# A change to a kernel

A Trainium2 kernel in raw Bass. Each change is traced through the code before it is run; then its result is given, and at the end why.

## The inputs

From the reference program:

~~~python
D_MODEL = 1024
BATCH = 1
SEQ = 256
DEPTH = 2
N_MIXERS = 4
D_FF = 2816
NORM_EPS = 1e-6
GN_EPS = 1e-5
ROPE_THETA = 10000.0
Q_BLOCK = 128
NEG_INF = -1e30
A_HEADS = 16
A_HEAD_DIM = 64
A_PATTERNS = ((128, 1), (512, 4), (2048, 16))
A_GROUPS = len(A_PATTERNS)
A_WIDTH = A_GROUPS * A_HEADS * A_HEAD_DIM
B_HEADS = 16
B_NOPE = 64
B_ROPE = 32
B_QK = B_NOPE + B_ROPE
B_VDIM = 64
B_Q_RANK = 384
B_KV_RANK = 256
C_HEADS = 8
C_KDIM = 128
C_VDIM = 256
C_CHUNK = 128
D_WIDTH = 1024
D_BLOCKS = 4
D_BLOCK = D_WIDTH // D_BLOCKS
D_CONV = 4
LRU_C = 8.0
f32 = jnp.float32
CTX_LEN = 256
GRID_W = 64
MLP_HIDDEN = 4 * D_MODEL
N_MOD = 6
NEG_INF_2 = -1e30
ATTN_HEADS = 16
ATTN_KV_HEADS = 4
ATTN_GROUP = ATTN_HEADS // ATTN_KV_HEADS
HEAD_DIM = D_MODEL // ATTN_HEADS
WINDOW = 128
ATTN_BLOCK = 128
ROPE_BASE = 10000.0
ROPE_AXIS_DIM = HEAD_DIM // 2
ROPE_FREQS = ROPE_AXIS_DIM // 2
GLA_HEADS = 4
GLA_KEY_DIM = D_MODEL // 2
GLA_VAL_DIM = D_MODEL
GLA_DK = GLA_KEY_DIM // GLA_HEADS
def setup_inputs(seed=0):
    out = dict(first_inputs(seed))
    for name, value in second_inputs(seed + 1).items():
        if name != "x":
            out[name + "_2"] = value
    return out
def setup_inputs(seed=0):
    import zlib
    import numpy as np
    out = dict(_drawn_inputs(seed))
    spreads = {}
    factors = {'a_q_gain': 5.801,
     'a_k_gain': 6.342,
     'b_q_a_gain': 6.968,
     'b_kv_a_gain': 3.906,
     'b_q_gain': 7.056,
     'b_k_gain': 6.516,
     'g_pre_mix_2': 5.454,
     'g_post_mix_2': 28.539,
     'g_pre_mlp_2': 23.847,
     'g_post_mlp_2': 31.843,
     'attn_sink_2': 8.0,
     'gla_gate_bias_2': 4.216,
     'gla_g_norm_2': 56.04}
    for name, (base, spread) in spreads.items():
        noise = np.random.default_rng([zlib.crc32(name.encode()), seed]).standard_normal(out[name].shape)
        drawn = base * np.exp(spread * noise) if base else spread * noise
        out[name] = jnp.asarray(drawn.astype(out[name].dtype))
    for name, factor in factors.items():
        out[name] = (out[name] * factor).astype(out[name].dtype)
    return out
~~~

## The kernel

This version passes the check below. Parts that the changes do not touch are left out, as marked.

~~~python
import math
import numpy as np
import concourse.bass as bass
import concourse.mybir as mybir
from concourse.alu_op_type import AluOpType as ALU
F32 = mybir.dt.float32
F32R = mybir.dt.float32r
I32 = mybir.dt.int32
ACT = mybir.ActivationFunctionType
AX = mybir.AxisListType.X
D = 1024
KT = 8
# ... lines 13 to 24 left out
MASK_A = 0
# ... lines 26 to 28 left out
AX_S = 1792
SEL = 1920
# ... lines 31 to 37 stand in the diff
    for tb in range(2):
        t = tb * 128 + p
        n = 128 * (tb + 1)
        s = np.arange(n)[None, :]
# ... lines 42 to 49 stand in the diff
        c[:, MASK_C + tb * 512 + 256:MASK_C + tb * 512 + 512] = np.where(np.abs(t - s) <= 128, 0.0, NEG)
    c[:, IDENT:IDENT + 128] = np.eye(128)
    inv = (np.float32(10000.0) ** (-np.arange(16, dtype=np.float32) * np.float32(2.0) / np.float32(32.0))).astype(np.float32)
    for tb in range(2):
# ... lines 54 to 66 left out
    for at, half in ((0, 32), (32, 16)):
# ... lines 68 to 71 left out
    same = (j // 64) == (i // 64)
    tri = np.concatenate([same & (j <= i), same & (j >= i)], 1).astype(np.int32)
    return c, freq, tri
class Signal:
    def __init__(self, handle, step=1):
        self.handle, self.step, self.n, self.at = handle, step, 0, {}
        self.fresh = set()
    def up(self, key):
        assert key not in self.fresh, key
        self.fresh.add(key)
        self.n += self.step
        self.at[key] = self.n
        return self.handle, self.step
    def name(self, key):
        self.at[key] = self.n
class Idle:
    def then_inc(self, handle, step):
        return self
# ... lines 90 to 96 left out
    def wait_ge(self, signal, key):
        if self.counting:
            return
        value = signal.at[key]
        if self.past.get(signal, 0) < value:
            self.past[signal] = value
            self.e.wait_ge(signal.handle, value)
# ... lines 104 to 110 left out
class Program:
    def __init__(self, nc, A, out):
        self.nc, self.A, self.out = nc, A, out
# ... lines 114 to 117 left out
        self.lin, self.turned, self.summed, self.spread = s["lin"], s["turned"], s["summed"], s["spread"]
        self.scored, self.weighed, self.modded, self.gla_mm = s["scored"], s["weighed"], s["modded"], s["gla_mm"]
        self.hi, self.r_act, self.xh, self.hh, self.silu = s["hi"], s["r_act"], s["xh"], s["hh"], s["silu"]
        self.sq_act, self.evac, self.expd, self.a_step, self.y_act = s["sq_act"], s["evac"], s["expd"], s["a_step"], s["y_act"]
        self.lo, self.r_dve, self.col, self.xl, self.mean = s["lo"], s["r_dve"], s["col"], s["xl"], s["mean"]
        self.diag, self.rstd_, self.gated_, self.prod, self.res = s["diag"], s["rstd"], s["gated"], s["prod"], s["res"]
        self.maxed, self.rotated, self.emptied, self.o_done = s["maxed"], s["rotated"], s["emptied"], s["o_done"]
        self.v_step, self.y_dve, self.mod = s["v_step"], s["y_dve"], s["mod"]
        self.ones, self.sq, self.powd, self.mul, self.hl = s["ones"], s["sq"], s["powd"], s["mul"], s["hl"]
        self.p_step, self.norm, self.res_pool = s["p_step"], s["norm"], s["res_pool"]
        self.ld_x, self.ld_ctx, self.ld_rows, self.ld_ident, self.ld_consts = (s[n] for n in LOADS[:5])
        self.ld_gains, self.ld_pos, self.ld_masks, self.ld_gate, self.store = s["ld_gains"], s["ld_pos"], s["ld_masks"], s["ld_gate"], s["store"]
# ... lines 130 to 143 left out
    def place(self):
        nc = self.nc
        at = (nc.sbuf_base + 63) // 64 * 64
# ... lines 147 to 170 left out
        self.tmp_at = at
        self.TMP = f("TMP", 4096)[:]
# ... lines 173 to 187 stand in the diff
        self.MR = f("MR", 512)[:]
        self.TR = self.small[:, 0:8]
# ... lines 190 to 197 left out
        self.PS = nc.alloc_psum_tensor("PS", [128, 8, 512], F32)
        I = self.CST
        self.ident = I[:, IDENT:IDENT + 128]
        self.phase_views()
    def phase_views(self):
        v, H, X0, X1 = self.view, self.h_at, self.x_at, self.x_at + 16384
        self.stage = [v(base, at, [128, 2048]).rearrange("p (b d) -> p b d", b=2) for base, at in ((X0, 2048), (H, 0))]
        self.rows = v(H, 2048, [128, 384]).rearrange("p (a b) -> p a b", a=3)
# ... lines 206 to 209 left out
        self.aQK = [[v(H, 3072 + 1536 * (2 * i + w), [128, 1536]).rearrange("p (g c) -> p g c", g=3) for w in range(2)] for i in range(2)]
        self.aSM = [v(H, 9216 + 768 * i, [128, 768]) for i in range(2)]
        self.aPT = [v(H, 10752 + 768 * i, [128, 768]) for i in range(2)]
# ... lines 213 to 238 left out
        two = lambda base, at: v(base, at, [128, 1024]).rearrange("p (e t) -> p e t", e=2)
# ... lines 240 to 260 left out
        self.ang_r, self.sn, self.hs = self.ang[:, 224:320], self.ang[:, 320:416], self.ang[:, 416:512]
    def tensor_program(self):
        self.stream, self.parted = [], []
        self.bank, self.bank_of = [[] for _ in range(8)], {}
# ... lines 265 to 323 left out
    def sync_program(self):
        self.start_sp()
        sp, masks = self.sp, {}
        at = [c for c, (src, nk, nn, tag) in enumerate(self.stream) if tag == "grid"][0]
# ... lines 328 to 335 left out
    def load_weights(self, c):
        src, nk, nn, tag = self.stream[c]
# ... lines 338 to 341 left out
    def pe_chunk(self, src, nk, nn, tag=""):
# ... lines 343 to 349 left out
    def act_begin(self, n=1, held=0):
        act = self.act
        for i in range(n):
            self.act_begun += 1
            while self.act_split < len(self.parted) and self.parted[self.act_split] < self.act_begun + AHEAD - (held if i + 1 == n else 0):
                q = self.act_split
                j = self.parted[q]
                _, nk, nn, _ = self.stream[j]
# ... lines 358 to 362 left out
    def dve_begin(self, n=1, held=0):
        dve = self.dve
        for i in range(n):
            self.dve_begun += 1
            while self.dve_split < len(self.parted) and self.parted[self.dve_split] < self.dve_begun + AHEAD - (held if i + 1 == n else 0):
                q = self.dve_split
                j = self.parted[q]
                _, nk, nn, _ = self.stream[j]
# ... lines 371 to 377 left out
    def empties(self, banks, *by):
        for b in banks:
            self.bank[b] = by
    def mm(self, out, l, r, start, stop, skip=False):
        return self.pe.e.matmul(out, l, r, start=start, stop=stop, skip_group_check=skip)
# ... lines 383 to 401 left out
    def pe_linear(self, src, x, b0, T, name, tag="", mid=None):
# ... lines 403 to 406 left out
        for k0 in range(0, nk_all, step):
            nk = min(step, nk_all - k0)
# ... lines 409 to 427 left out
    def pe_tokens(self, src, tag, h, b, at, name, wtag=""):
# ... lines 429 to 431 left out
        for tb in range(2):
# ... lines 433 to 444 left out
        for tb in range(2):
# ... lines 446 to 455 left out
        for tb in range(2):
# ... lines 457 to 462 left out
    def pe_spread(self, tag, h, b):
        pe = self.pe
        dg = self.std[:, 256 * h:256 * h + 256]
        for tb in range(2):
# ... lines 467 to 470 left out
            self.mm(self.PS[:, b, 256 + 128 * tb:384 + 128 * tb], self.ONES, dg[:, o], True, True).then_inc(*self.spread.up((tag, tb)))
    def dve_mean(self, tag, h, ps, summed):
        dve, T = self.dve, self.TR[:, 4 * h:4 * h + 4]
        dve.wait_ge(self.summed, summed)
        dve.e.tensor_scalar(T[:, 2:4], ps, 1.0 / D, EPS, ALU.mult, ALU.add).then_inc(*self.mean.up(tag))
# ... lines 476 to 482 left out
        for tb in range(2):
# ... lines 484 to 488 left out
    def pool_fold(self, SQ, key):
        pool = self.pool
        pool.e.tensor_tensor(SQ[:, 0:2], SQ[:, 0:2], SQ[:, 2:4], ALU.add).then_inc(*self.p_step.up(("fold", key)))
        pool.wait_ge(self.p_step, ("fold", key))
        pool.e.tensor_tensor(SQ[:, 0], SQ[:, 0], SQ[:, 1], ALU.add).then_inc(*self.sq.up(key))
    def tiles(self, t):
        return t.rearrange("p (k t) -> p k t", k=KT)
    def feed_act(self, tag, q, slot, at, ready, free):
# ... lines 497 to 502 left out
        for k in range(4 * q, 4 * q + 4):
            act.e.activation(self.XH[slot][:, k, :], R[:, k, :], ACT.Copy, scale=self.COL[:, at + k:at + k + 1]).then_inc(*self.xh.up((tag, k)))
# ... lines 505 to 524 left out
    def res_dve(self, tag, half, factor):
# ... lines 526 to 528 left out
        dve.e.scalar_tensor_tensor(r, self.PS[:, b0:b0 + 4, 0:256], factor, r, ALU.mult, ALU.add).then_inc(*self.res.up((tag, half)))
# ... lines 530 to 533 left out
    SIZES = [sum(r for _, _, r in group) for group in ROWS]
    def start_sp(self):
        sp, A = self.sp, self.A
        by_tokens = lambda a: a.rearrange("(b p) d -> p b d", p=128)
        sp.e.dma_start(self.CST[:, IDENT:CONST_W], A["const"][:, IDENT:CONST_W]).then_inc(*self.ld_ident.up("ident"))
        sp.e.dma_start(self.stage[1], by_tokens(A["x"][0])).then_inc(*self.ld_x.up("x"))
        for i, group in enumerate(self.ROWS):
            at = 0
            for n, pat, r in group:
                sp.e.dma_start(self.rows[at:at + r, i, :], A[n].rearrange(pat, p=128)).then_inc(*self.ld_rows.up(n))
                at += r
        self.ld_rows.name("rows")
        for c in range(FIRST):
# ... lines 547 to 557 stand in the diff
    def start_pool(self):
        pool = self.pool
# ... lines 560 to 564 left out
    def start_pe(self):
        pe = self.pe
        pe.wait_ge(self.ld_rows, "rows")
        pe.wait_ge(self.ld_ident, "ident")
        for i, n in enumerate(self.SIZES):
            self.tr(self.PS[:, 4 + i, 0:n], self.rows[0:n, i, :], n).then_inc(*self.turned.up(("rows", i)))
# ... lines 571 to 581 left out
    def residual_act(self, h):
        act = self.act
        for k2 in (0, 2):
            act.wait_ge(self.turned, ("residual", h, k2))
            act.e.activation(self.R[:, h, 2 * k2:2 * k2 + 2, :].rearrange("p k t -> p (k t)"), self.PS[:, k2, :], ACT.Copy).then_inc(*self.r_act.up((h, k2)))
# ... lines 587 to 595 left out
    def start_dve(self):
        dve, at = self.dve, 0
        for i, n in enumerate(self.SIZES):
            dve.wait_ge(self.turned, ("rows", i))
# ... lines 600 to 613 left out
        act.e.activation(self.hs, self.ang_r, ACT.Sin, scale=0.5).then_inc(*self.a_step.up("half"))
# ... lines 615 to 626 left out
        hs = self.ang[:, 416:512]
        cs = self.ang[:, 512:608].rearrange("p (b f) -> p b f", b=2)
        self.sn, self.hs, self.ang_r = self.ang[:, 320:416], hs, r
        def chain(key):
            dve.wait_ge(self.v_step, key)
        up = lambda key: self.v_step.up(key)
# ... lines 633 to 730 left out
        nxt, slot, at = self.FEEDS[s]
# ... lines 732 to 742 left out
                act.e.activation(self.tiles(self.TMP[:, 2048:4096])[:, 4 * half:4 * half + 4, :], self.R[:, 1, 4 * half:4 * half + 4, :], ACT.Square).then_inc(*self.sq_act.up(("grid", half)))
# ... lines 744 to 746 left out
        dve, tag, PS = self.dve, f"f{s}", self.PS
# ... lines 748 to 770 left out
        nxt, slot, at = self.FEEDS[s]
# ... lines 772 to 841 left out
    def modulation_pe(self):
        pe, PS = self.pe, self.PS
# ... lines 844 to 851 left out
        before = None
        for l in range(2):
            w = self.A["w_mod_2"][l]
            for n in range(12):
                for k0 in (0, 4):
                    c, wr, _ = self.pe_chunk(w[k0 * 128:k0 * 128 + 512, n * 512:n * 512 + 512], 4, 512, "mod")
# ... lines 858 to 868 left out
                before = (l, n)
# ... lines 870 to 893 left out
    def modulation_dve(self):
        dve = self.dve
        def turn(l, n, b2):
            bm = self.COL[:, 112 + 48 * l + 4 * n:116 + 48 * l + 4 * n].unsqueeze(2).to_broadcast([128, 4, 2])
            dve.wait_ge(self.modded, (l, n))
            dve.e.tensor_tensor(self.MOD[:, l, 4 * n:4 * n + 4, :], self.PS[:, b2, 0:8].rearrange("p (n s) -> p n s", s=2), bm, ALU.add).then_inc(*self.mod.up((l, n, "sum")))
            g = {1: (0, 48, 1.0), 2: (1, 64, 0.0), 4: (2, 80, 1.0), 5: (3, 96, 0.0)}.get(n // 2)
            if n % 2 and g:
# ... lines 902 to 904 left out
                dve.e.scalar_tensor_tensor(self.MA[:, l, a], self.MOD[:, l, 4 * n - 4:4 * n + 4, :], plus, col, ALU.add, ALU.mult).then_inc(*self.mod.up((l, n, "gain")))
            self.mod.name((l, n))
        b2 = yield
        before = None
        for l in range(2):
            for n in range(12):
# ... lines 911 to 914 left out
                before = (l, n)
# ... lines 916 to 929 left out
    def turn_o_act(self, tag, h):
        act = self.act
        for k2 in range(4):
            act.wait_ge(self.turned, (tag, "o", k2))
            act.e.activation(self.XH[h][:, 2 * k2:2 * k2 + 2, :].rearrange("p k t -> p (k t)"), self.PS[:, k2, :], ACT.Copy).then_inc(*self.xh.up((tag, 2 * k2)))
    def turn_o_dve(self, tag, h):
        dve = self.dve
        for k2 in range(4):
            o = slice(2 * k2, 2 * k2 + 2)
# ... lines 939 to 956 left out
            self.feed_dve(nxt, half, 0, at, [(self.res, (tag, half))], self.x_free(nxt))
    def attn_out_pool(self, tag, nxt):
# ... lines 959 to 969 stand in the diff
            b = i % 2
# ... lines 971 to 974 left out
                self.empties([7], (self.mean, "dil"))
# ... lines 976 to 982 stand in the diff
                for tb in range(2):
                    o = pair * 256 + tb * 128
                    m = self.tr(PS[:, b, o:o + 128], QR[kind][:, tb * 256 + pair * 128:tb * 256 + pair * 128 + 128])
# ... lines 986 to 1015 stand in the diff
                    m = self.tr(PS[:, b, i * 128:i * 128 + 128], self.aSM[u][:, (c0 + i) * 128:(c0 + i) * 128 + 128])
                m.then_inc(*self.turned.up(("dil", "p", hs, s, c0)))
# ... lines 1018 to 1033 stand in the diff
            m.then_inc(*self.weighed.up(("dil", hs, s)))
        for hs in range(-1, 4):
            for i in range(10):
                if hs + 1 < 4 and i < 9:
# ... lines 1038 to 1049 stand in the diff
                self.empties([7], (self.o_done, ("dil", hs)))
        self.attn_out_pe("dil", self.aO, (self.o_done, ("dil", 3)), w_out)
    def dilated_act(self):
        act, PS = self.act, self.PS
        nm, den, sq = self.small[:, 34:36], self.small[:, 40:48], self.aT[0]
        squared = None
        def proj(hs, i):
            nonlocal squared
            g, kind = divmod(i, 3)
            b, hb = i % 2, hs % 2
            act.wait_ge(self.lin, ("dil", hs, i))
            if kind == 2:
# ... lines 1062 to 1064 left out
                for tb in range(2):
                    t = act.e.activation(self.aV[hb][:, g, 256 * tb:256 * tb + 256], PS[:, b, 256 * tb:256 * tb + 256], ACT.Copy, scale=self.TR[:, 4 + tb:5 + tb])
# ... lines 1067 to 1072 left out
        def turn(hs, i):
            kind, g = self.DIL_TURN[i]
            act.wait_ge(self.turned, ("dil", kind, hs, g))
            if hs > 1:
                act.wait_ge(self.weighed, ("dil", hs - 2, 7))
# ... lines 1078 to 1084 stand in the diff
            if hs:
# ... lines 1086 to 1098 stand in the diff
                    self.act_begin()
                if hs + 1 < 4 and i in self.DIL_TURN:
# ... lines 1101 to 1110 stand in the diff
                    self.fill_act(0)
        self.attn_out_act("dil", "f1", 16)
    def dilated_dve(self):
        dve, PS = self.dve, self.PS
        ss, rs = self.small[:, 16:24], self.small[:, 24:32]
        mx, nm = self.small[:, 32:34], self.small[:, 34:36]
        den, rd = self.small[:, 40:48], self.small[:, 48:56]
# ... lines 1118 to 1120 left out
        def proj(hs, i):
            if (hs, i) == (0, 0):
                self.dve_mean("dil", 1, PS[:, 7, 256:258], "dil")
            if i % 3 < 2:
                dve.wait_ge(self.sq_act, ("dil", hs, i))
                if self.past_norm:
                    dve.wait_ge(self.norm, self.past_norm)
# ... lines 1128 to 1144 stand in the diff
            g, kind = divmod(i, 3)
            b = i % 2
# ... lines 1147 to 1150 left out
            dve.e.tensor_tensor(h8(XR[kind]), h8(PS[:, b, :]), rs.unsqueeze(2).to_broadcast([128, 8, 64]), ALU.mult).then_inc(*self.emptied.up(("dil", kind, hs, g)))
            dve.wait_ge(self.emptied, ("dil", kind, hs, g))
            dve.e.tensor_tensor(a, x, bc(C, 0, 64), ALU.mult).then_inc(*self.v_step.up(("dil", "cos", hs, i)))
            dve.wait_ge(self.v_step, ("dil", "cos", hs, i))
            dve.wait_ge(self.p_step, ("dil", "sin", hs, i))
            dve.e.tensor_tensor(q, q, a, ALU.add).then_inc(*self.rotated.up(("dil", kind, hs, g)))
        def turn_p(hs, s):
            u = s % 2
            dve.wait_ge(self.turned, ("dil", "p", hs, s, 0))
            if (hs, s) > (0, 1):
                dve.wait_ge(self.weighed, ("dil", hs, s - 2) if s > 1 else ("dil", hs - 1, s + 6))
            b = self.bank_of["dil", "p", hs, s, 0]
            dve.e.tensor_copy(self.aPT[u][:, 0:384], PS[:, b, 0:384]).then_inc(*self.emptied.up(("dil", "p", hs, s)))
        self.past_norm = None
        for hs in range(-1, 4):
            for i in range(10):
# ... lines 1167 to 1178 stand in the diff
                continue
            dve.wait_ge(self.weighed, ("dil", hs, 7))
# ... lines 1181 to 1188 left out
    def dilated_pool(self):
        pool = self.pool
        ss, rs = self.small[:, 16:24], self.small[:, 24:32]
        XR, QR = [self.TMP[:, 512 * i:512 * i + 512] for i in range(2)], [self.TMP[:, 1024 + 512 * i:1536 + 512 * i] for i in range(2)]
        f = lambda t: t.rearrange("p (b h d) -> p b h d", b=2, h=4)
        two = lambda t: t.rearrange("p (b h) -> p b h", b=2)
# ... lines 1195 to 1197 left out
        for hs in range(4):
            for i in range(9):
                g, kind = divmod(i, 3)
# ... lines 1201 to 1210 left out
                pool.e.tensor_scalar(rs, ss, 1.0 / 64, EPS, ALU.mult, ALU.add).then_inc(*self.p_step.up(key("mean")))
# ... lines 1212 to 1214 left out
                pool.e.tensor_tensor(two(rs), two(rs), tr(4), ALU.mult).then_inc(*self.norm.up(("dil", hs, i)))
# ... lines 1216 to 1230 left out
    def latent_pe(self):
        pe, PS = self.pe, self.PS
# ... lines 1233 to 1235 left out
        spare = 1
# ... lines 1237 to 1244 left out
        for _ in range(FILL_LATENTS):
# ... lines 1246 to 1254 left out
        def up(src, kt0, nk, nn, b0, name):
            c, wh, wl = self.pe_chunk(src, nk, nn)
            for tb in range(2):
                xs = slice(tb * 128, tb * 128 + 128)
                for k in range(nk):
                    pe.wait_ge(self.lo, c)
                    pe.wait_ge(self.xl, ("latc", kt0 + k))
                    if k == 0:
                        self.pe_bank(b0 + tb)
                    m = self.mm3(PS[:, b0 + tb, 0:nn], (self.bCH[:, kt0 + k, xs], self.bCL[:, kt0 + k, xs]), (wh[:, k, :], wl[:, k, :]), k == 0, k == nk - 1)
            m.then_inc(*self.lin.up(c))
            self.lin.name(name)
# ... lines 1267 to 1278 left out
        def score(hs, hd):
            b = 4 + hd % 2
            q, k = self.bQK[hs % 2]
            self.pe_bank(b)
            for w in range(2):
                pe.wait_ge(self.evac, ("lat", w, hs, 1))
            for tb in range(2):
                o, n = 128 * tb, 128 + 128 * tb
                m = self.mm(PS[:, b, o:o + n], q[:, hd, tb * 128:tb * 128 + 128], k[:, hd, 0:n], True, True)
            m.then_inc(*self.scored.up(("lat", hs, hd)))
            self.empties([b], (self.maxed, ("lat", hs, hd)))
        def turn_p(hs, hd):
            nonlocal spare
            b = spare = 7 - spare
            pe.wait_ge(self.expd, ("lat", hs, hd))
            self.pe_bank(b)
            for i in range(3):
                m = self.tr(PS[:, b, i * 128:i * 128 + 128], self.bSM[hd % 2][:, i * 128:i * 128 + 128])
            m.then_inc(*self.turned.up(("lat", "p", hs, hd)))
            self.bank_of["lat", "p", hs, hd] = b
            self.empties([b], (self.emptied, ("lat", "p", hs, hd)))
        def pv(hs, hd):
            pe.wait_ge(self.emptied, ("lat", "p", hs, hd))
            pe.wait_ge(self.evac, ("lat", "v", hs))
            if hd == 0:
                self.pe_bank(7)
            for tb in range(2):
                for kb in range(tb + 1):
                    i = tb + kb
                    m = self.mm(PS[:, 7, tb * 256 + hd * 64:tb * 256 + hd * 64 + 64], self.bPT[hd % 2][:, i * 128:i * 128 + 128], self.bV[hs % 2][:, kb, hd, :], kb == 0, kb == tb)
            m.then_inc(*self.weighed.up(("lat", hs, hd)))
        for hs in range(-1, 4):
# ... lines 1311 to 1332 left out
    def latent_act(self):
        act, PS, sm, CQ = self.act, self.PS, self.small, self.bCQ
# ... lines 1335 to 1348 left out
        before = (self.evac, ("lat", "in", 2))
        for tb in range(2):
            for i, (a, z) in enumerate(((0, 384), (384, 640))):
                act.wait_ge(*before)
                act.e.activation(junk[:, 0:z - a], CQ[:, tb, a:z], ACT.Square, accum_out=ss[:, 2 * i + tb:2 * i + tb + 1]).then_inc(*self.sq_act.up(("lat", "c", tb, i)))
                before = (self.sq_act, ("lat", "c", tb, i))
        for tb in range(2):
            act.wait_ge(*before)
            act.e.activation(junk[:, 0:32], CQ[:, tb, 640:672], ACT.Square, accum_out=sskr[:, tb:tb + 1]).then_inc(*self.sq_act.up(("lat", "kr", tb)))
            before = (self.sq_act, ("lat", "kr", tb))
        for _ in range(FILL_LATENTS):
# ... lines 1360 to 1388 left out
        def score(hs, hd):
            u = hd % 2
            SM = self.bSM[u]
            act.wait_ge(self.v_step, ("lat", "neg", hs, hd))
            if hs:
                act.wait_ge(self.v_step, ("lat", "recip", hs - 1))
            for tb in range(2):
                o, n = 128 * tb, 128 + 128 * tb
                t = act.e.activation(SM[:, o:o + n], SM[:, o:o + n], ACT.Exp, bias=nm[:, 2 * u + tb:2 * u + tb + 1], accum_out=den[:, tb * 4 + hd:tb * 4 + hd + 1])
            t.then_inc(*self.expd.up(("lat", hs, hd)))
        self.act_settle()
        for hs in range(-1, 4):
# ... lines 1401 to 1418 left out
    def latent_dve(self):
        dve, PS, sm, CQ = self.dve, self.PS, self.small, self.bCQ
        rs, sskr = sm[:, 20:24], sm[:, 24:26]
        ss8, rs8 = [sm[:, 32:40], sm[:, 128:136]], [sm[:, 40:48], sm[:, 136:144]]
        mx, nm, den, rd = sm[:, 48:52], sm[:, 52:56], sm[:, 56:64], sm[:, 64:72]
# ... lines 1424 to 1433 left out
        for tb in range(2):
# ... lines 1435 to 1437 left out
        for _ in range(FILL_LATENTS):
# ... lines 1439 to 1482 left out
        def score(hs, hd):
            b, u = 4 + hd % 2, hd % 2
            SM = self.bSM[u]
            dve.wait_ge(self.scored, ("lat", hs, hd))
            if (hs, hd) > (0, 1):
                dve.wait_ge(self.turned, ("lat", "p", hs, hd - 2) if hd > 1 else ("lat", "p", hs - 1, hd + 2))
            for tb in range(2):
                o, n = 128 * tb, 128 + 128 * tb
                t = dve.e.tensor_tensor_reduce(SM[:, o:o + n], PS[:, b, o:o + n], self.CST[:, MASK_B + o:MASK_B + o + n], 1.0, -3e38, ALU.add, ALU.max, mx[:, 2 * u + tb:2 * u + tb + 1])
            t.then_inc(*self.maxed.up(("lat", hs, hd)))
            dve.wait_ge(self.maxed, ("lat", hs, hd))
            dve.e.tensor_scalar(nm[:, 2 * u:2 * u + 2], mx[:, 2 * u:2 * u + 2], -1.0, None, ALU.mult).then_inc(*self.v_step.up(("lat", "neg", hs, hd)))
        def turn_p(hs, hd):
            dve.wait_ge(self.turned, ("lat", "p", hs, hd))
            if (hs, hd) > (0, 1):
                dve.wait_ge(self.weighed, ("lat", hs, hd - 2) if hd > 1 else ("lat", hs - 1, hd + 2))
            b = self.bank_of["lat", "p", hs, hd]
            dve.e.tensor_copy(self.bPT[hd % 2], PS[:, b, 0:384]).then_inc(*self.emptied.up(("lat", "p", hs, hd)))
        for hs in range(-1, 4):
# ... lines 1502 to 1564 left out
        for hs in range(4):
# ... lines 1566 to 1609 left out
    def to_y_dve(self, key, half, h, p, lin, before):
        dve = self.dve
        y, _ = self.y_of(half, h)
# ... lines 1613 to 1735 left out
        PS = self.PS
# ... lines 1737 to 1798 left out
        PS = self.PS
# ... lines 1800 to 1820 left out
        per, nb = 4096 // T, 1024 // T
# ... lines 1822 to 1847 left out
        per, nb = 4096 // T, 1024 // T
# ... lines 1849 to 1884 left out
    def mlp_dve(self, l):
        per = 16 if l else 8
        for grp in range(32 // per):
# ... lines 1888 to 1891 left out
            before = lambda half, h: self.y_made(grp == 1, ("mlp", l, grp - 1, half, h))
# ... lines 1893 to 1906 left out
        per, nb = 4096 // T, 1024 // T
# ... lines 1908 to 1933 left out
    def grid_pe(self):
        pe, PS, TMP = self.pe, self.PS, self.TMP
# ... lines 1936 to 1978 left out
        spare = 3
# ... lines 1980 to 1996 left out
        def score(g, i):
            seg, hd, o = self.GRID_STEPS[i]
            pair, j = divmod(hd, 2)
            n = 512 if seg else 256
            rows = slice(64 * j, 64 * j + 64)
            tb = 2 * seg + o
            b = 4 + i % 2
            pe.wait_ge(self.evac, ("grid", "q", g, pair))
            pe.wait_ge(self.emptied, ("grid", "k", 3))
            self.pe_bank(b)
            self.mm(PS[:, b, 0:n], self.cQT[g % 2][rows, pair, tb * 128:tb * 128 + 128], self.cKT[rows, g, 0:n], True, True).then_inc(*self.scored.up(("grid", g, i)))
            self.empties([b], (self.maxed, ("grid", g, i)))
        def turn_p(g, i):
            nonlocal spare
            n = 4 if self.GRID_STEPS[i][0] else 2
            b = spare = self.GRID_SPARE[spare]
            pe.wait_ge(self.expd, ("grid", g, i))
            self.pe_bank(b)
            for k in range(n):
                m = self.tr(PS[:, b, k * 128:k * 128 + 128], self.cSM[i % 2][:, k * 128:k * 128 + 128])
            m.then_inc(*self.turned.up(("grid", "p", g, i)))
            self.bank_of["grid", "p", g, i] = b
            self.empties([b], (self.emptied if i % 2 else self.evac, ("grid", "p", g, i)))
        def pv(g, i):
            seg, hd, o = self.GRID_STEPS[i]
            n = 4 if seg else 2
            pe.wait_ge(self.emptied if i % 2 else self.evac, ("grid", "p", g, i))
            pe.wait_ge(self.evac, ("grid", "in", 5, 1))
            if i % 8 == 0:
                self.pe_bank(7)
            for k in range(n):
                m = self.mm(PS[:, 7, o * 256 + hd * 64:o * 256 + hd * 64 + 64], self.cPT[i % 2][:, k * 128:k * 128 + 128], self.cV[:, k, g * 64:g * 64 + 64], k == 0, k == n - 1)
            m.then_inc(*self.weighed.up(("grid", g, i)))
            if i % 8 == 7:
                self.empties([7], (self.o_done, ("grid", g, seg)))
        for _ in queries(0):
# ... lines 2033 to 2049 left out
    def grid_act(self):
        act, PS, TMP = self.act, self.PS, self.TMP
# ... lines 2052 to 2056 left out
        self.prenorm_act("grid", 1, 0, 0, self.tiles(TMP[:, 0:2048]))
# ... lines 2058 to 2064 left out
        act.e.activation(xr, PS[:, 1, :], ACT.Copy).then_inc(*self.evac.up(("grid", "in", 4, 1)))
        act.wait_ge(self.lin, ("grid", "in", 5))
        for h in range(2):
            act.e.activation(self.cV[:, 2 * h:2 * h + 2, :].rearrange("p b c -> p (b c)"), PS[:, 2 + h, :], ACT.Copy).then_inc(*self.evac.up(("grid", "in", 5, h)))
        self.act_begin()
        def queries(g):
# ... lines 2071 to 2081 left out
            act.e.activation(qf[s][:, 0:2, :].rearrange("p b n -> p (b n)"), PS[:, 0, :], ACT.Copy).then_inc(*self.evac.up(("grid", "in", g, 0)))
            act.wait_ge(self.p_step, ("grid", "turn", g - 1 if g else 4, 1))
            act.e.activation(xr, PS[:, 1, :], ACT.Copy).then_inc(*self.evac.up(("grid", "in", g, 1)))
# ... lines 2085 to 2087 left out
            for pair in range(2):
                act.wait_ge(self.turned, ("grid", "q", g, pair))
                if g > 1:
                    act.wait_ge(self.weighed, ("grid", g - 2, 15))
                act.e.activation(self.cQT[s][:, pair, :], PS[:, self.bank_of["grid", "q", g, pair], :], ACT.Copy).then_inc(*self.evac.up(("grid", "q", g, pair)))
        def score(g, i):
            seg, hd, o = self.GRID_STEPS[i]
            u, n = i % 2, 512 if seg else 256
            act.wait_ge(self.v_step, ("grid", "neg", g, i))
            if g:
                act.wait_ge(self.v_step, ("grid", "recip", g - 1, seg))
            act.e.activation(self.cSM[u][:, 0:n + 1], self.cSM[u][:, 0:n + 1], ACT.Exp, bias=nm[:, u:u + 1], scale=0.125, accum_out=dens[seg][:, 4 * o + hd:4 * o + hd + 1]).then_inc(*self.expd.up(("grid", g, i)))
        def turn_p(g, i):
            if i % 2:
                return
            n = 4 if self.GRID_STEPS[i][0] else 2
            act.wait_ge(self.turned, ("grid", "p", g, i))
            if (g, i) > (0, 1):
                act.wait_ge(self.weighed, ("grid", g, i - 2) if i > 1 else ("grid", g - 1, i + 14))
            act.e.activation(self.cPT[0][:, 0:n * 128], PS[:, self.bank_of["grid", "p", g, i], 0:n * 128], ACT.Copy).then_inc(*self.evac.up(("grid", "p", g, i)))
        for _ in queries(0):
            pass
        for g in range(4):
            nxt = queries(g + 1) if g < 3 else iter(())
            for i in range(18):
                if i < 16:
                    score(g, i)
                if i % 2 == 1:
                    next(nxt, None)
                if 1 <= i < 17:
                    turn_p(g, i - 1)
            for _ in nxt:
# ... lines 2120 to 2123 left out
    def grid_dve(self):
        dve, PS = self.dve, self.PS
# ... lines 2126 to 2132 stand in the diff
        self.prenorm_dve("grid", 1, 0, 0, self.tiles(self.TMP[:, 0:2048]), [(self.res, ("f3", 1))])
        for g in range(4):
            dve.wait_ge(self.turned, ("grid", "k", g))
            dve.e.tensor_copy(self.cKT[:, g, :], PS[:, 4 + g % 2, :]).then_inc(*self.emptied.up(("grid", "k", g)))
        self.dve_begin()
        def score(g, i):
            seg, hd, o = self.GRID_STEPS[i]
            b, u, n = 4 + i % 2, i % 2, 512 if seg else 256
            SM = self.cSM[u]
            col = sk8[:, 4 * g + hd:4 * g + hd + 1]
            dve.wait_ge(self.scored, ("grid", g, i))
            dve.wait_ge(self.ld_masks, "grid")
            dve.wait_ge(self.v_step, ("grid", "sink"))
            if (g, i) > (0, 1):
                dve.wait_ge(self.turned, ("grid", "p", g, i - 2) if i > 1 else ("grid", "p", g - 1, i + 14))
            dve.e.tensor_tensor_reduce(SM[:, 0:n], PS[:, b, 0:n], self.CST[:, 512 * o:512 * o + n], 1.0, col, ALU.add, ALU.max, mx[:, u:u + 1]).then_inc(*self.maxed.up(("grid", g, i)))
            dve.e.tensor_copy(SM[:, n:n + 1], col)
            dve.wait_ge(self.maxed, ("grid", g, i))
            dve.e.tensor_scalar(nm[:, u:u + 1], mx[:, u:u + 1], -0.125, None, ALU.mult).then_inc(*self.v_step.up(("grid", "neg", g, i)))
        def turn_p(g, i):
            if i % 2 == 0:
                return
            n = 4 if self.GRID_STEPS[i][0] else 2
            dve.wait_ge(self.turned, ("grid", "p", g, i))
            if (g, i) > (0, 1):
                dve.wait_ge(self.weighed, ("grid", g, i - 2) if i > 1 else ("grid", g - 1, i + 14))
            dve.e.tensor_copy(self.cPT[1][:, 0:n * 128], PS[:, self.bank_of["grid", "p", g, i], 0:n * 128]).then_inc(*self.emptied.up(("grid", "p", g, i)))
        def pv(g, i):
            if i % 8 < 7:
                return
            seg = i // 8
            dve.wait_ge(self.weighed, ("grid", g, i))
            dve.e.reciprocal(rd, dens[seg]).then_inc(*self.v_step.up(("grid", "recip", g, seg)))
            dve.wait_ge(self.v_step, ("grid", "recip", g, seg))
            for o in range(2):
                dst = self.cO[:, 2 * seg + o, g * 256:g * 256 + 256].rearrange("p (h d) -> p h d", h=4)
                t = dve.e.tensor_tensor(dst, PS[:, 7, o * 256:o * 256 + 256].rearrange("p (h d) -> p h d", h=4),
                                        rd[:, 4 * o:4 * o + 4].unsqueeze(2).to_broadcast([128, 4, 64]), ALU.mult)
            t.then_inc(*self.o_done.up(("grid", g, seg)))
# ... lines 2172 to 2209 left out
                pool.e.tensor_tensor(x[:, b], x[:, b], C[:, b].unsqueeze(1).to_broadcast([128, 4, 64]), ALU.mult).then_inc(*self.p_step.up(("grid", "cos", n, b)))
# ... lines 2211 to 2215 left out
    def gla_sp(self):
        sp, A = self.sp, self.A
# ... lines 2218 to 2228 left out
    def gla_pe(self):
        pe, PS = self.pe, self.PS
# ... lines 2231 to 2239 left out
        for k in range(KT):
            xh, xl, _ = self.x_both(("mlp0n1", "mlp0n0"))(k)
# ... lines 2242 to 2282 left out
        def chunks(h, d):
# ... lines 2284 to 2294 left out
            for i in range(4):
# ... lines 2296 to 2302 left out
                else:
                    c = i - 1 if d == 0 else 4 - i
                    rows = slice(64 * (c % 2), 64 * (c % 2) + 64)
# ... lines 2306 to 2344 left out
        act, PS = self.act, self.PS
# ... lines 2346 to 2409 left out
        for _ in ahead:
# ... lines 2411 to 2439 left out
        dve, PS = self.dve, self.PS
# ... lines 2441 to 2492 left out
        for _ in ahead:
# ... lines 2494 to 2573 left out
        for _ in ahead:
# ... lines 2575 to 2607 left out
    def finish_sp(self):
        sp = self.sp
# ... lines 2610 to 2638 left out
~~~

## The check

Each version is built for the chip and then run in the instruction-level simulator with its race detector on. The run must end, and the outputs must be finite and agree with the reference within bounds. A version can fail by a data race, a semaphore race, a deadlock, NaN or inf, wrong values, a read of memory that it has not written, or a refusal by the build. The simulator fills memory that was never written with NaN and refuses most reads of bytes that still belong to an earlier tile. The race detector takes semaphore waits and drains, with what follows from them, as order. Queue order serves between TensorE's matmuls and transposes, except in the row-tile case below; on another engine it does not order a compute instruction's write after an earlier compute instruction's read, whatever the distance. It also counts as data races, when nothing orders them, two engines on one PSUM bank and 32-partition quadrant, reads included; two matmuls from different row tiles of one tiling mode into one bank and quadrant; and two Pool instructions in which different Q7 cores both read or both write the same 16 partitions, the cores being counted from each operand's start partition. A wait on an engine's compute instruction covers its earlier compute instructions. Most reads of SBUF or PSUM bytes last written under another tensor's name are refused, padding included.

## Change 1, to the kernel above

~~~diff
--- before.py
+++ after.py
@@ -31,7 +31,8 @@
 CONST_W = 1922
 MASK_C = 1922
 RESET = 2946
-CONST_ALL = 3458
+MASK_X = 3458
+CONST_ALL = 3714
 def constants():
     c = np.zeros((128, CONST_ALL), np.float32)
     p = np.arange(128)[:, None]
@@ -42,8 +43,10 @@
         causal = s <= t
         for g, (window, dil) in enumerate(((128, 1), (512, 4), (2048, 16))):
             ok = causal & (t - s <= window) & ((t - s) % dil == 0)
-            at = MASK_A + (0 if tb == 0 else 384) + g * n
+            at = MASK_A + (768 if tb == 0 else 0) + g * n
             c[:, at:at + n] = np.where(ok, 0.0, NEG)
+        if tb:
+            c[:, MASK_X:MASK_X + 256] = c[:, MASK_A + 512:MASK_A + 768]
         at = MASK_B + (0 if tb == 0 else 128)
         c[:, at:at + n] = np.where(causal, 0.0, NEG)
         s = np.arange(256)[None, :]
@@ -173,15 +176,17 @@
         self.std = f("std", 512)[:]
         self.rstd_at = at
         self.rstd = f("rstd", 512)[:]
-        self.cst_at = at
-        self.CST = f("CST", CONST_W)[:]
+        self.cst_at = at + 1024
+        masks = f("CST", 256 + CONST_W)[:]
+        self.XMASK, self.CST = masks[:, 0:256], masks[:, 256:]
+        self.aM = [self.CST[:, MASK_A + 768:MASK_A + 1152], [self.CST[:, MASK_A:MASK_A + 768], masks[:, MASK_A:MASK_A + 768]]]
         self.TRI = sb("TRI", [128, 256], I32, self.cst_at + 2048)[:]
         self.FRQ = f("FRQ", 48)[:]
         self.ONES = f("ONES", 128)[:]
         self.MH = f("MH", 16)[:]
         self.COL = f("COL", 240)[:]
         self.TAB = f("TAB", 2 * 4 * 64 + 2 * 2 * 96 + 2 * 2 * 32)[:]
-        self.small = f("small", 512)[:]
+        self.small = f("small", 256)[:]
         self.MOD = f("MOD", 192)[:].rearrange("p (l n s) -> p l n s", l=2, s=2)
         self.MA = f("MA", 128)[:].rearrange("p (l a k s) -> p l a k s", l=2, a=4, s=2)
         self.CS = f("CS", 256)[:].rearrange("p (k m) -> p k m", k=KT)
@@ -547,11 +552,12 @@
             self.load_weights(c)
         sp.e.dma_start(self.stage[0], by_tokens(A["ctx_2"][0])).then_inc(*self.ld_ctx.up("ctx"))
         sp.e.dma_start(self.CST[:, 0:IDENT], A["const"][:, 0:IDENT]).then_inc(*self.ld_consts.up("masks"))
+        sp.e.dma_start(self.XMASK, A["const"][:, MASK_X:MASK_X + 256]).then_inc(*self.ld_consts.up("mask before"))
         sp.e.dma_start(self.FRQ, A["freq"]).then_inc(*self.ld_consts.up("freq"))
         self.ld_consts.name("consts")
         for n, a, z in (("a_q_gain", 0, 64), ("a_k_gain", 64, 128), ("b_q_gain", 128, 224), ("b_k_gain", 224, 320)):
             sp.e.dma_start(self.gbc[:, a:z], A[n][0].partition_broadcast(128)).then_inc(*self.ld_gains.up(n))
-        sp.e.dma_start(self.small[:, 496:512], A["attn_sink_2"][0].partition_broadcast(128)).then_inc(*self.ld_gains.up("sink"))
+        sp.e.dma_start(self.small[:, 232:248], A["attn_sink_2"][0].partition_broadcast(128)).then_inc(*self.ld_gains.up("sink"))
         self.ld_gains.name("gains")
         with self.nc.allow_non_contiguous_dma(reason="256 positions"):
             sp.e.dma_start(self.posi, A["positions"][0].rearrange("(b p) -> p b", p=128)).then_inc(*self.ld_pos.up("pos"))
@@ -959,11 +965,19 @@
         for half in range(2):
             self.feed_pool(nxt, half, [(self.res, (tag, half))], [])
     DIL_TURN = {2: (0, 0), 4: (1, 0), 5: (0, 1), 7: (1, 1), 8: (0, 2), 9: (1, 2)}
+    def dil_step(self, s):
+        pair, r = divmod(s, 4)
+        tb, j = divmod(r, 2)
+        flat = self.PS[:, 2:5, :].rearrange("p b n -> p (b n)")
+        at = (768 if tb else 1024) * j
+        return 2 * pair + j, tb, flat[:, at:at + 384 * (tb + 1)]
+    def dil_order(self, s):
+        return (2, 0, 1) if s % 4 == 3 else (0, 1, 2)
     def dilated_pe(self):
         pe, PS = self.pe, self.PS
         w_in, w_out = self.A["a_w_in"][0], self.A["a_w_out"][0]
         QR = [self.TMP[:, 1024 + 512 * i:1536 + 512 * i] for i in range(2)]
-        spare = 3
+        spare = 5
         def proj(hs, i):
             g, kind = divmod(i, 3)
             c0 = kind * 3072 + g * 1024 + hs * 256
@@ -976,7 +990,7 @@
         def turn(hs, i):
             nonlocal spare
             kind, g = self.DIL_TURN[i]
-            b = spare = 9 - spare
+            b = spare = 11 - spare
             pe.wait_ge(self.rotated, ("dil", kind, hs, g))
             self.pe_bank(b)
             for pair in range(2):
@@ -986,30 +1000,34 @@
             m.then_inc(*self.turned.up(("dil", kind, hs, g)))
             self.bank_of["dil", kind, hs, g] = b
             self.empties([b], (self.evac, ("dil", kind, hs, g)))
-        def score(hs, s):
-            hd, tb = divmod(s, 2)
-            pair, j = divmod(hd, 2)
-            hb, u = hs % 2, s % 2
+        def scores(hs, s0):
+            hb, tb = hs % 2, s0 // 2 % 2
             n = 128 * (tb + 1)
-            rows = slice(64 * j, 64 * j + 64)
-            b = 2 + 2 * u
-            flat = PS[:, b:b + 2, :].rearrange("p b n -> p (b n)")
-            banks = [b, b + 1] if tb else [b]
-            for x in banks:
+            for x in (2, 3, 4) if tb else (2, 4):
                 self.pe_bank(x)
-            for g in range(3):
-                q = self.aQK[hb][0][rows, g, pair * 256 + tb * 128:pair * 256 + tb * 128 + 128]
-                k = self.aQK[hb][1][rows, g, pair * 256:pair * 256 + n]
-                pe.wait_ge(self.evac, ("dil", 0, hs, g))
-                pe.wait_ge(self.evac, ("dil", 1, hs, g))
-                m = self.mm(flat[:, g * n:g * n + n], q, k, True, True)
-            m.then_inc(*self.scored.up(("dil", hs, s)))
-            self.empties(banks, (self.maxed, ("dil", hs, s)))
+            for i in range(3):
+                for s in (s0, s0 + 1):
+                    hd, _, out = self.dil_step(s)
+                    pair, j = divmod(hd, 2)
+                    rows = slice(64 * j, 64 * j + 64)
+                    g = self.dil_order(s)[i]
+                    q = self.aQK[hb][0][rows, g, pair * 256 + tb * 128:pair * 256 + tb * 128 + 128]
+                    k = self.aQK[hb][1][rows, g, pair * 256:pair * 256 + n]
+                    for p in range(3):
+                        pe.wait_ge(self.evac, ("dil", 0, hs, p))
+                        pe.wait_ge(self.evac, ("dil", 1, hs, p))
+                    m = self.mm(out[:, i * n:i * n + n], q, k, True, True)
+                    if i == 2:
+                        m.then_inc(*self.scored.up(("dil", hs, s)))
+            self.empties([2], (self.maxed, ("dil", hs, s0)))
+            self.empties([4], (self.maxed, ("dil", hs, s0 + 1)))
+            if tb:
+                self.empties([3], (self.maxed, ("dil", hs, s0 + 1)))
         def turn_p(hs, s):
             nonlocal spare
-            u, n = s % 2, 3 * (s % 2 + 1)
+            u, n = s % 2, 3 * (s // 2 % 2 + 1)
             for c0 in range(0, n, 3):
-                b = spare = 9 - spare
+                b = spare = 11 - spare
                 pe.wait_ge(self.expd, ("dil", hs, s))
                 self.pe_bank(b)
                 for i in range(3):
@@ -1018,16 +1036,17 @@
                 self.bank_of["dil", "p", hs, s, c0] = b
                 self.empties([b], (self.evac if c0 else self.emptied, ("dil", "p", hs, s)))
         def pv(hs, s):
-            hd, tb = divmod(s, 2)
+            hd, tb, _ = self.dil_step(s)
             u, hb = s % 2, hs % 2
             nk = tb + 1
             for i in range(3 * nk):
-                g, kb = divmod(i, nk)
+                o, kb = divmod(i, nk)
+                g = self.dil_order(s)[o]
                 pe.wait_ge(self.emptied, ("dil", "p", hs, s))
                 if tb:
                     pe.wait_ge(self.evac, ("dil", "p", hs, s))
                 pe.wait_ge(self.evac, ("dil", "v", hs, g))
-                if s < 2:
+                if s == 0:
                     self.pe_bank(7)
                 m = self.mm(PS[:, 7, tb * 256 + hd * 64:tb * 256 + hd * 64 + 64], self.aPT[u][:, i * 128:i * 128 + 128],
                             self.aV[hb][:, g, kb * 256 + hd * 64:kb * 256 + hd * 64 + 64], i == 0, i == 3 * nk - 1)
@@ -1038,12 +1057,14 @@
                     proj(hs + 1, i)
                 if hs + 1 < 4 and i in self.DIL_TURN:
                     turn(hs + 1, i)
-                if hs >= 0 and i < 8:
-                    score(hs, i)
-                if hs >= 0 and 1 <= i < 9:
+                if hs >= 0 and i in (0, 2, 4, 6):
+                    scores(hs, i)
+                if hs >= 0 and i in (1, 3, 5, 7):
                     turn_p(hs, i - 1)
-                if hs >= 0 and i >= 2:
+                    turn_p(hs, i)
+                if hs >= 0 and i in (2, 4, 6, 8):
                     pv(hs, i - 2)
+                    pv(hs, i - 1)
                 if hs == 3 and i in FILL_DILATED:
                     self.pe_mods.send((0, 1))
             if hs >= 0:
@@ -1078,7 +1099,7 @@
             b = self.bank_of["dil", kind, hs, g]
             act.e.activation(self.aQK[hs % 2][kind][:, g, :], PS[:, b, :], ACT.Copy).then_inc(*self.evac.up(("dil", kind, hs, g)))
         def score(hs, s):
-            hd, tb = divmod(s, 2)
+            hd, tb, _ = self.dil_step(s)
             u = s % 2
             SM = self.aSM[u][:, 0:384 * (tb + 1)]
             act.wait_ge(self.v_step, ("dil", "neg", hs, s))
@@ -1086,13 +1107,13 @@
                 act.wait_ge(self.v_step, ("dil", "recip", hs - 1))
             act.e.activation(SM, SM, ACT.Exp, bias=nm[:, u:u + 1], accum_out=den[:, tb * 4 + hd:tb * 4 + hd + 1]).then_inc(*self.expd.up(("dil", hs, s)))
         def turn_p(hs, s):
-            if s % 2 == 0:
+            if s // 2 % 2 == 0:
                 return
             act.wait_ge(self.turned, ("dil", "p", hs, s, 3))
             if (hs, s) > (0, 1):
                 act.wait_ge(self.weighed, ("dil", hs, s - 2) if s > 1 else ("dil", hs - 1, s + 6))
             b = self.bank_of["dil", "p", hs, s, 3]
-            act.e.activation(self.aPT[1][:, 384:768], PS[:, b, 0:384], ACT.Copy).then_inc(*self.evac.up(("dil", "p", hs, s)))
+            act.e.activation(self.aPT[s % 2][:, 384:768], PS[:, b, 0:384], ACT.Copy).then_inc(*self.evac.up(("dil", "p", hs, s)))
         for hs in range(-1, 4):
             for i in range(10):
                 if hs + 1 < 4 and i < 9:
@@ -1101,10 +1122,12 @@
                     turn(hs + 1, i)
                 if hs + 1 < 4 and i < 9:
                     proj(hs + 1, i)
-                if hs >= 0 and i < 8:
+                if hs >= 0 and i in (0, 2, 4, 6):
                     score(hs, i)
-                if hs >= 0 and 1 <= i < 9:
+                    score(hs, i + 1)
+                if hs >= 0 and i in (1, 3, 5, 7):
                     turn_p(hs, i - 1)
+                    turn_p(hs, i)
                 if hs >= 0:
                     self.act_settle()
                 if hs == 3 and i in FILL_DILATED:
@@ -1128,17 +1151,15 @@
                 self.past_norm = ("dil", hs, i)
                 dve.e.tensor_reduce(ss, h8(self.aT[0]), AX, ALU.add).then_inc(*self.v_step.up(("dil", "sum", hs, i)))
         def score(hs, s):
-            tb, u = s % 2, s % 2
-            n = 128 * (tb + 1)
-            b = 2 + 2 * u
-            flat = PS[:, b:b + 2, :].rearrange("p b n -> p (b n)")
-            SM = self.aSM[u][:, 0:3 * n]
-            mask = self.CST[:, MASK_A + 384 * tb:MASK_A + 384 * tb + 3 * n]
+            u = s % 2
+            hd, tb, PSM = self.dil_step(s)
+            SM = self.aSM[u][:, 0:384 * (tb + 1)]
+            mask = self.aM[1][u] if tb else self.aM[0]
             dve.wait_ge(self.scored, ("dil", hs, s))
             dve.wait_ge(self.ld_consts, "consts")
             if (hs, s) > (0, 1):
-                dve.wait_ge(self.turned, ("dil", "p", hs, s - 2, 3 * tb) if s > 1 else ("dil", "p", hs - 1, s + 6, 3 * tb))
-            dve.e.tensor_tensor_reduce(SM, flat[:, 0:3 * n], mask, 1.0, -3e38, ALU.add, ALU.max, mx[:, u:u + 1]).then_inc(*self.maxed.up(("dil", hs, s)))
+                dve.wait_ge(self.turned, ("dil", "p", hs, s - 2, 3 - 3 * tb) if s > 1 else ("dil", "p", hs - 1, s + 6, 3))
+            dve.e.tensor_tensor_reduce(SM, PSM, mask, 1.0, -3e38, ALU.add, ALU.max, mx[:, u:u + 1]).then_inc(*self.maxed.up(("dil", hs, s)))
             dve.wait_ge(self.maxed, ("dil", hs, s))
             dve.e.tensor_scalar(nm[:, u:u + 1], mx[:, u:u + 1], -1.0, None, ALU.mult).then_inc(*self.v_step.up(("dil", "neg", hs, s)))
         def rotate(hs, i):
@@ -1167,12 +1188,14 @@
                 if hs + 1 < 4 and i < 9:
                     self.dve_begin()
                     proj(hs + 1, i)
-                if hs >= 0 and i < 8:
+                if hs >= 0 and i in (0, 2, 4, 6):
                     score(hs, i)
+                    score(hs, i + 1)
                 if hs + 1 < 4 and i < 9 and i % 3 < 2:
                     rotate(hs + 1, i)
-                if hs >= 0 and 1 <= i < 9:
+                if hs >= 0 and i in (1, 3, 5, 7):
                     turn_p(hs, i - 1)
+                    turn_p(hs, i)
                 if hs == 3 and i in FILL_DILATED:
                     self.dve_mods.send(1)
             if hs < 0:
@@ -2126,7 +2149,7 @@
         sk8 = self.small[:, 88:104]
         mx, nm = self.small[:, 104:106], self.small[:, 106:108]
         dens, rd = [self.small[:, 160 + 8 * i:168 + 8 * i] for i in range(2)], self.small[:, 116:124]
-        dve.e.tensor_scalar(sk8, self.small[:, 496:512], 8.0, None, ALU.mult).then_inc(*self.v_step.up(("grid", "sink")))
+        dve.e.tensor_scalar(sk8, self.small[:, 232:248], 8.0, None, ALU.mult).then_inc(*self.v_step.up(("grid", "sink")))
         self.dve_begin()
         self.dve_mean("grid", 1, PS[:, 4:6, 0], ("grid", 1))
         self.dve_spread("grid", 1, 4)
~~~

### Trace

1. Hunks in order.
- Constants: `MASK_X = 3458`, `CONST_ALL` 3714; the tb=1 masks move to columns 0:768, tb=0 to 768:1152; a copy of g=2, tb=1 goes to `MASK_X`.
- `place`: tensor "CST" grows by 256 columns in front (`XMASK`), `cst_at` moves by 1024 bytes, `aM` views are new, `small` shrinks to 256.
- `start_sp`: a DMA into `XMASK` on `ld_consts`; the sink moves to `small[:, 232:248]`.
- `dil_step`, `dil_order`: s maps to (head, tb, output in banks 2 to 4).
- `dilated_pe`: spare banks 5/6; `scores` interleaves two heads; `turn_p`, `pv` run in pairs; `pe_bank(7)` only at s = 0.
- `dilated_act`, `dilated_dve`: new mapping, `aPT[s % 2]`, new `turned` keys, paired calls.
- `grid_dve`: reads the sink at 232:248.

2. Space and aliases. CST adds 1024 bytes, `small` gives up 1024: net zero. `cst_at = at + 1024` is still the address of `self.CST[:, 0]`, so `TRI` keeps its place relative to it. The highest printed `small` columns are 160:176 (`dens`) and 136:144; none touches 232:248 or passes 256. The uses of `small` in the gla, ffn and mlp code are left out.

3. Masks. `aM[0]` is CST 768:1152, tb=0, g order 0,1,2, 128 each. `aM[1][0]` is CST 0:768. `aM[1][1]` is `masks[:, 0:768]` = XMASK (g=2), then CST 0:512 (g=0, g=1), the order (2, 0, 1) that `dil_order` gives for s % 4 == 3, where u = 1 and tb = 1. `c[:, 512:768]` is filled before it is copied, in the same tb=1 trip. `XMASK` is a slice of the tensor "CST", written by its DMA; `name("consts")` follows three DMAs, value 48, and DVE waits for that full count.

4. Step mapping. s=0: head 0, tb 0, flat 0:384 (bank 2). s=1: head 1, tb 0, flat 1024:1408 (bank 4). s=2: head 0, tb 1, flat 0:768 (bank 2, bank 3 cols 0:256). s=3: head 1, tb 1, flat 768:1536 (bank 3 cols 256:512, bank 4). s=4 to 7 repeat with heads 2, 3. Each matmul is 128 or 256 columns at a multiple of its width, so none crosses a bank. All are single `True, True` matmuls. `pv` uses the same `dil_order` for V, with `aPT` block i = o·2 + kb, matching `aSM` column o·256 + kb·128. `den` columns tb·4 + hd stay distinct.

5. Row tiles. `rows = slice(64 * j, 64 * j + 64)`: the even s contracts over partitions 0:64, the odd s over 64:128. These are two row tiles of one mode, each writing 128 output partitions. The Trainium skill, "PSUM — Partial Sum Buffer", states that different row tiles may not write one bank at the same time and that software must synchronise them. For s0 = 0 the tiles go to banks 2 and 4, disjoint. For s0 = 2 the issue order is:
- i=0: s=2 to flat 0:256 (bank 2); s=3 to flat 768:1024 (bank 3 cols 256:512, row tile 64).
- i=1: s=2 to 256:512 (bank 2); s=3 to 1024:1280 (bank 4).
- i=2: s=2 to 512:768 (bank 3 cols 0:256, row tile 0); s=3 to 1280:1536 (bank 4).

6. Does anything order the two bank 3 writes? Between them stand only `pe.wait_ge(self.evac, ("dil", 0, hs, p))` and `("dil", 1, hs, p)`. All six keys were met before the first matmul of `scores(0, 0)`, so `if self.past.get(signal, 0) < value` emits nothing. `scored.up` rides only on the i == 2 matmuls, and no PE wait on `scored` or drain appears. The distance is two matmuls, and the check does not accept queue order across row tiles. Different columns of the bank do not help, since the rule is bank and quadrant. Before the change each `score` wrote one row tile into its own banks (2 for u=0, 4 and 5 for u=1), and reuse passed through `pe_bank` on `maxed`, which orders the matmuls. Here the `pe_bank` calls all precede the loop. The pair of writes to bank 3 in `scores(0, 2)` is unordered on every schedule, and recurs at s0 = 6 and for every hs.

7. Readers of bank 3. DVE `score(hs, 2)` waits on `scored` of s=2, attached to the fifth matmul; the sixth writes bank 4, which this read does not touch. Both readers are DVE. `empties([3], maxed s0+1)` covers both reads, as the later DVE instruction covers the earlier. No PE/DVE collision arises there.

8. Spare banks. 11 − 5 = 6, then 5: clear of score banks 2 to 4, proj banks 0/1 and bank 7. At i = 3, `turn_p(2)` takes two banks, emptied by DVE (c0=0) and ACT (c0=3); `turn_p(3)` waits on those through `pe_bank`. DVE `turn_p(2)` needs `turned` c0=0, issued by PE at i = 3 ahead of `turn_p(3)`, and `weighed` s=0, issued by PE at i = 2. ACT `turn_p(2)` needs the same `weighed`. Both are issued earlier, so no cycle forms here. Lines 1167 onward put `rotate(hs + 1, i)` before the DVE `turn_p`; PE issues `proj(hs + 1, i)` before its own `turn_p`, so that input is available.

9. `aSM` reuse keys. s=2 (tb 1) waits ("p", hs, 0, 0), the only chunk of s=0; s=4 (tb 0) waits ("p", hs, 2, 3), the last chunk of s=2; s=0, 1 wait (hs−1, 6 or 7, 3). For (0,0) and (0,1) the wait is skipped. Each key exists and is raised at i−1 on PE. `aPT[u]` writes wait `weighed` s−2 or (hs−1, s+6), same u. `mx`/`nm` column u: `nm` for s+2 follows `turned` of s, which follows `expd` of s.

10. Early waits in `scores`. All three g of `evac` for hs are needed at i = 0; `turn(hs, 9)` ran in the previous hs trip on PE and ACT, so the keys come earlier. `pe_bank(7)` at s == 0 covers later `pv` matmuls by PE order; these contract over all 128 partitions. Handover of banks 5 and 6 into and out of this phase rests on `self.bank`, whose earlier entries are left out.

11. Weighing. Values, masks, keys and space hold up, and no deadlock shows. One fault is certain: in `scores(0, 2)` the row tile 64 matmul at i=0 and the row tile 0 matmul at i=2 both write bank 3 with no semaphore or drain between them. The unseen `small` uses belong to later phases and could only fail afterwards or at build. The forecast is a data race on PSUM bank 3.

Verdict before the run: it fails with a data race (chance of passing: 17 in 100).

### Result

The version failed with a data race.

~~~text
PsumBankConflict: PSUM bank conflict (core 0): PE WRITE(PS) and the earlier PE WRITE(PS) both use PSUM bank 3, partitions 0-31, and nothing orders them: the earlier instruction is PE instruction #2247 and engine PE is only synchronized with PE instructions through #2190. PSUM collision: two Tensor Engine matmuls from different row tiles (stationary operands at SBUF partitions 64 and 0, tiling mode 64x128) write the same PSUM bank quadrant (partitions 0-127 and 0-127) without ordering. The PE array runs different row tiles of one tiling mode concurrently; on trn2 this is NRT error 1004 (PSUM_COLLISION) at 4 or more fp32 columns per matmul and silently wrong sums at 1-2 columns.
Prior Instruction I-2551 :  PE Matmult out=[dt.float32@PS_set+1792:[[4096, 128], [1, 256]]] in=[dt.float32@al10_93_set+99328:[[1536, 64], [1, 256]], dt.float32@al9_92_set+99456:[[1536, 64], [1, 128]]] start_tensor_calc=True stop_tensor_calc=True tile_size=(64, 128) tile_position=(64, 0) 
Current Instruction I-2554 :  PE Matmult out=[dt.float32@PS_set+1536:[[4096, 128], [1, 256]]] in=[dt.float32@al10_93_set+1024:[[1536, 64], [1, 256]], dt.float32@al9_92_set+1152:[[1536, 64], [1, 128]]] start_tensor_calc=True stop_tensor_calc=True tile_size=(64, 128) tile_position=(0, 0)  update:S[scored]++1
~~~

## Trying a fix

Steps 5 and 6 found this fault. #2247 at `PS` offset 1792 is the s=3 matmul of i=0, from partition 64. The current write at 1536 is the s=2 matmul of i=2, from partition 0. Synchronisation only through #2190 is the missing wait between them.

~~~diff
--- before.py
+++ after.py
@@ -1017,5 +1017,9 @@
                         pe.wait_ge(self.evac, ("dil", 0, hs, p))
                         pe.wait_ge(self.evac, ("dil", 1, hs, p))
+                    if tb and i == 2:
+                        pe.wait_ge(self.scored, ("dil", "row", hs, s0))
                     m = self.mm(out[:, i * n:i * n + n], q, k, True, True)
+                    if tb and i == 0 and s > s0:
+                        m.then_inc(*self.scored.up(("dil", "row", hs, s0)))
                     if i == 2:
                         m.then_inc(*self.scored.up(("dil", hs, s)))
~~~

The first bank 3 matmul now raises `scored`, and PE waits for that count before the other row tile writes bank 3, at s0 = 2 and 6 of every hs. The wait follows its increment in PE order, so it cannot deadlock. Eight more counts shift all later `scored` values, which go by key through `at`. The DVE waits still count everything earlier. The left-out uses of `small` and later phases, which the stop hid, remain the main risk. Chance of passing: 77 in 100.

The patched version passed the check.

The run passed and bears out the cause; the patched version was not run on a chip. The patch cures the fault: the wait on the odd matmul's own increment orders the two bank 3 writes at both s0 = 2 and s0 = 6. At i == 2 the s0 + 1 matmul asks for the same key and adds nothing. What it gives up is any overlap of the i=2 matmuls with those of i=0; the wait does not cover those of i=1. The printed code shows no other place to mend.

## Why change 1 failed

The rule, in the message and in the Trainium skill, "PSUM — Partial Sum Buffer": different row tiles of one tiling mode must not write one bank and quadrant at once, whatever the columns, and software must synchronise them. In the passing kernel each `score` used one row tile, with `pe_bank` before it.

On a chip an overlap raises error 1004 at 256 columns, by message and skill page alike; whether writes with two matmuls between them overlap is not run.

The trace in hindsight. Steps 5 and 6 decided it, and both hold. One detail of step 9 is false: the keys that s=0 and s=1 wait for are not raised at i−1 but at i = 7 of the trip before, which is earlier still, so nothing hung on it. Steps 6, 8 and 10 assumed what `pe_bank` does, whose body is left out; steps 2 and 10 marked the unseen `small` uses and the handover of banks 5 and 6 as open. Step 11 placed the unseen `small` uses in later phases, which the printed code does not show. The patched version differs from the failing one in the wait and the increment that it waits for, so those doubts are settled for the simulator check.

To carry over. When matmuls from different row tiles of one tiling mode are interleaved or their outputs repacked, map every output to its PSUM bank and quadrants. Where two row tiles write one bank and quadrant, even at disjoint columns, find a wait that is actually emitted, or a drain, that puts the later write after the earlier matmul's completion. The order may also come through a later PE instruction or another engine, as it does through `maxed`.
